# A change to a kernel

A Trainium2 kernel in Tile. Each change is traced through the code before it is run; then its result is given, and at the end why.

## The inputs

From the reference program:

~~~python
D_MODEL = 1024
BATCH = 1
SEQ = 512
DEPTH = 2
HEAD_DIM = 64
SC_WIDTH = 512
SC_TAPS = 3
DA_HEADS = 8
DA_WIDTH = DA_HEADS * HEAD_DIM
DA_PAIRS = ((128, 1), (512, 4), (2048, 16))
CC_WIDTH = 512
CC_TAPS = 31
SB_HEADS = 8
SB_WIDTH = SB_HEADS * HEAD_DIM
BLOCK_Q = 128
D_FF = 2816
FFN_TAPS = 3
REL_BUCKETS = 32
REL_MAX_DIST = 2048
EPS = 1e-6
N_EVEN = (DEPTH + 1) // 2
N_ODD = DEPTH // 2
EVEN_IN = 3 * SC_WIDTH + 3 * DA_WIDTH
EVEN_MIX = SC_WIDTH + DA_WIDTH
ODD_IN = 2 * CC_WIDTH + 3 * SB_WIDTH
ODD_MIX = CC_WIDTH + SB_WIDTH
kernel_name = "hybrid_shortconv_dilated_conformer_stickbreak"
_drawn_inputs = setup_inputs
def setup_inputs(seed: int = 0) -> dict:
    key = jax.random.key(seed)
    ks = jax.random.split(key, 20)
    nrm = lambda k, shape, scale: jax.random.normal(k, shape, jnp.float32) * scale
    return {
        "x": nrm(ks[0], (BATCH, SEQ, D_MODEL), 1.0),
        "norm_g": 1.0 + nrm(ks[1], (DEPTH, 4, D_MODEL), 0.05),
        "rel_bias": nrm(ks[2], (REL_BUCKETS, DA_HEADS), 0.5),
        "w_in_even": nrm(ks[3], (N_EVEN, D_MODEL, EVEN_IN), D_MODEL ** -0.5),
        "w_out_even": nrm(ks[4], (N_EVEN, EVEN_MIX, D_MODEL), EVEN_MIX ** -0.5),
        "w_sc": nrm(ks[5], (N_EVEN, SC_TAPS, SC_WIDTH), SC_TAPS ** -0.5),
        "w_in_odd": nrm(ks[6], (N_ODD, D_MODEL, ODD_IN), D_MODEL ** -0.5),
        "w_out_odd": nrm(ks[7], (N_ODD, ODD_MIX, D_MODEL), ODD_MIX ** -0.5),
        "w_cc": nrm(ks[8], (N_ODD, CC_TAPS, CC_WIDTH), CC_TAPS ** -0.5),
        "b_cc": nrm(ks[9], (N_ODD, CC_WIDTH), 0.02),
        "ln_cc_g": 1.0 + nrm(ks[10], (N_ODD, CC_WIDTH), 0.05),
        "ln_cc_b": nrm(ks[11], (N_ODD, CC_WIDTH), 0.02),
        "w_up": nrm(ks[12], (DEPTH, D_MODEL, 2 * D_FF), D_MODEL ** -0.5),
        "w_ffn_conv": nrm(ks[13], (DEPTH, FFN_TAPS, D_FF), FFN_TAPS ** -0.5),
        "b_ffn_conv": nrm(ks[14], (DEPTH, D_FF), 0.02),
        "w_down": nrm(ks[15], (DEPTH, D_FF, D_MODEL), D_FF ** -0.5),
    }
def setup_inputs(seed=0):
    import zlib
    import numpy as np
    out = dict(_drawn_inputs(seed))
    spreads = {}
    factors = {'b_cc': 3.66, 'ln_cc_b': 7.483, 'b_ffn_conv': 3.616}
    for name, (base, spread) in spreads.items():
        noise = np.random.default_rng([zlib.crc32(name.encode()), seed]).standard_normal(out[name].shape)
        drawn = base * np.exp(spread * noise) if base else spread * noise
        out[name] = __import__('jax').numpy.asarray(drawn.astype(out[name].dtype))
    for name, factor in factors.items():
        out[name] = (out[name] * factor).astype(out[name].dtype)
    return out
~~~

## The kernel

This version passes the check below.

~~~python
import math
from contextlib import ExitStack
import concourse.bass as bass
import concourse.tile as tile
from concourse import mybir
from concourse.masks import make_identity
from concourse._compat import with_exitstack
F32 = mybir.dt.float32
F32R = mybir.dt.float32r
BF16 = mybir.dt.bfloat16
AF = mybir.ActivationFunctionType
ALU = mybir.AluOpType
PSUM = bass.MemoryType.PSUM
DRAM = bass.MemoryType.DRAM
P = 128
S = 512
NT = S // P
D = 1024
KD = D // P
DFF = 2816
NF = DFF // P
ROUNDS = ((0, 8), (8, 7), (15, 7))
NH = 8
HD = 64
EPS = 1e-6
NEG = -1e30
TW = 640
NB_T4 = 25
NB_T2 = 7
NB_RBC = 2
NB_WR = 4
NB_WH = 6
NWARM = 10
NG = 2
NPART = 3
LN_AT = (("a", 4, 0), ("a", 4, 2), ("a", 4, 3), ("a", 5, 2), ("a", 6, 0))
C_AT = 1
Q_EVEN = (2, 1.5, 1.5, 1.5, 1.5, 1.5, 1.5, 1.4)
Q_ODD = (3.5, 3, 1, 1, 1, 1, 1, 1)
PRE_FILL = 6
POOL_CONV = (1, 3)
NB_CP = 2
W_PRE = 0.8
W_UNIT = 1.5
MANUAL = {mybir.EngineType.PE}
VO_NG = 0
VO_SC = VO_NG + 64
VO_CC = VO_SC + 12
VO_BCC = VO_CC + 124
VO_LNG = VO_BCC + 4
VO_LNB = VO_LNG + 4
VO_FC = VO_LNB + 4
VO_FB = VO_FC + 132
VW = VO_FB + 44
@with_exitstack
def trunk_kernel(ctx, tc, xT, vecs, relb, onehot, lnc, maskb,
                 w1e, wve, woe, w1o, wvo, woo, wup, wd0, wd1, wd2, outT):
    nc = tc.nc
    wdn = (wd0, wd1, wd2)
    cpool = ctx.enter_context(tc.tile_pool(name="cpool", bufs=1))
    wpool = ctx.enter_context(tc.tile_pool(name="wpool", bufs=1))
    big = ctx.enter_context(tc.tile_pool(name="big", bufs=1))
    tmp = ctx.enter_context(tc.tile_pool(name="tmp", bufs=1))
    sml = ctx.enter_context(tc.tile_pool(name="sml", bufs=4))
    psd = ctx.enter_context(tc.tile_pool(name="psd", bufs=1, space=PSUM))
    dram = ctx.enter_context(tc.tile_pool(name="dram", bufs=1, space=DRAM))
    cnt = [0]
    last_v = [None]
    def nm(s):
        cnt[0] += 1
        return f"{s}{cnt[0]}"
    def T4(shape=(P, 2, S), dt=F32R, n="t4"):
        return big.tile(list(shape), dt, tag="t4", name=nm(n), bufs=NB_T4)
    def T2(n="t2", shape=(P, S), dt=F32):
        return tmp.tile(list(shape), dt, tag="t2", name=nm(n), bufs=NB_T2)
    def PB(n="ps"):
        return psd.tile([P, S], F32, tag="ps", name=nm(n), bufs=8)
    def SM(n, w=NT):
        return sml.tile([P, w], F32, tag=n, name=nm(n))
    def vc(i):
        return vec[:, i:i + 1]
    HV = ((0, 0, S // 2), (1, S // 2, S))
    warm = cpool.tile([P, S], BF16, name="warm")
    nc.gpsimd.memset(warm, 0.0)
    wps = PB("warm")
    for _ in range(NWARM):
        nc.tensor.matmul(wps, warm[:, 0:P], warm, start=True, stop=True)
    vec = cpool.tile([P, VW], F32, name="vec")
    nc.scalar.dma_start(vec, vecs)
    x_t = [cpool.tile([P, S], F32, name=f"x{k}") for k in range(KD)]
    def load_x(ks):
        for k in ks:
            nc.sync.dma_start(x_t[k], xT[k])
    ident = cpool.tile([P, P], F32, name="ident")
    make_identity(nc, ident)
    identb = cpool.tile([P, P], BF16, name="identb")
    nc.vector.tensor_copy(identb, ident)
    onesd = cpool.tile([P, 1], F32, name="onesd")
    nc.vector.memset(onesd, 1.0 / D)
    onesc = cpool.tile([P, 1], F32, name="onesc")
    nc.vector.memset(onesc, 1.0 / 512)
    mhalf = cpool.tile([P, NT], F32, name="mhalf")
    nc.vector.memset(mhalf, -0.5)
    rb_sb = cpool.tile([32, NH], F32, name="rb_sb")
    nc.gpsimd.dma_start(rb_sb, relb)
    oh_sb = T4((32, TW), F32, "oh")
    nc.gpsimd.dma_start(oh_sb, onehot)
    lc_sb = T4((1, TW), F32, "lc")
    nc.gpsimd.dma_start(lc_sb, lnc)
    one8 = cpool.tile([1, NH], F32, name="one8")
    nc.vector.memset(one8, 1.0)
    mk_sb = cpool.tile([P, P], BF16, name="mk_sb")
    mk_f = T2("mkf", (P, P))
    nc.gpsimd.dma_start(mk_f, maskb)
    nc.vector.tensor_copy(mk_sb, mk_f)
    def wsplit(raw, wh, wl, sl):
        nc.scalar.copy(wh[:, sl], raw[:, sl])
        last_v[0] = nc.vector.tensor_tensor(wl[:, sl], raw[:, sl], wh[:, sl].bitcast(F32), op=ALU.subtract).ins
    def walloc(n):
        raw = wpool.tile([P, n], F32, tag="wr", name=nm("wr"), bufs=NB_WR)
        wh = wpool.tile([P, n], F32R, tag="wh", name=nm("wh"), bufs=NB_WH)
        wl = wpool.tile([P, n], F32R, tag="wl", name=nm("wl"), bufs=NB_WH)
        return raw, wh, wl
    def wchunk(src, n):
        raw, wh, wl = walloc(n)
        nc.sync.dma_start(raw, src)
        wsplit(raw, wh, wl, slice(0, n))
        return wh, wl
    def kview(w):
        return w.rearrange("p (k c) -> p k c", c=P)
    def wtile(src, nk):
        wh, wl = wchunk(src, nk * P)
        return kview(wh), kview(wl)
    def mm3(ps, ah, al, bh, bl, first, last):
        nc.tensor.matmul(ps, ah, bh, start=first, stop=False)
        nc.tensor.matmul(ps, ah, bl, start=False, stop=False)
        nc.tensor.matmul(ps, al, bh, start=False, stop=last)
    def kstep(ps, w, k, r, first, last, c0=0, c1=S):
        mm3(ps[:, c0:c1], w[0][:, k], w[1][:, k], r[:, 0, c0:c1], r[:, 1, c0:c1], first, last)
    def mm_tile(ps, w, rhs, nk, c0=0, c1=S):
        for k in range(nk):
            kstep(ps, w, k, rhs[k], k == 0, k == nk - 1, c0, c1)
    def split(dst_h, dst_l, src):
        nc.scalar.copy(dst_h, src)
        last_v[0] = nc.vector.tensor_tensor(dst_l, src, dst_h.bitcast(F32), op=ALU.subtract).ins
    def col_sum(accs, ones, t0=0, t1=NT):
        ps = PB("st")
        for t in range(t0, t1):
            for i, a in enumerate(accs):
                nc.tensor.matmul(ps[:, t:t + 1], a[:, t * P:(t + 1) * P], ones,
                                 start=(i == 0), stop=(i == len(accs) - 1))
        return ps
    def rsq(col, ps, t0=0, t1=NT):
        c0 = SM("c0")
        nc.vector.tensor_scalar(c0[:, t0:t1], ps[:, t0:t1], EPS, None, ALU.add)
        nc.gpsimd.tensor_tensor(col[:, t0:t1], c0[:, t0:t1], mhalf[:, t0:t1], ALU.pow)
    def bcast(col, t0=0, t1=NT):
        ps = PB("bc")
        for t in range(t0, t1):
            nc.tensor.matmul(ps[:, t * P:(t + 1) * P], col[:, t:t + 1].broadcast_to([P, P]), ident,
                             start=True, stop=True)
        return ps
    def ng(l, i, k):
        return vc(VO_NG + (l * 4 + i) * KD + k)
    def RBC():
        return tmp.tile([P, S], F32, tag="rbc", name=nm("rbc"), bufs=NB_RBC)
    class Norm:
        def __init__(self):
            self.us = [T4(n="u") for _ in range(KD)]
            self.col = SM("col")
            self.bc = RBC()
    def make_u(nr, l, i, k, c0, c1):
        g, u, x = ng(l, i, k), nr.us[k], x_t[k]
        nc.scalar.activation(u[:, 0, c0:c1], x[:, c0:c1], AF.Copy, scale=g)
        nc.vector.scalar_tensor_tensor(u[:, 1, c0:c1], x[:, c0:c1], g, u[:, 0, c0:c1].bitcast(F32),
                                       op0=ALU.mult, op1=ALU.subtract)
    def sqadd(acc, y, k, c0, c1):
        if k == 0:
            nc.scalar.activation(acc[:, c0:c1], y[:, c0:c1], AF.Square)
            return None
        sq = T2("sq")
        nc.scalar.activation(sq[:, c0:c1], y[:, c0:c1], AF.Square)
        nc.vector.tensor_tensor(acc[:, c0:c1], acc[:, c0:c1], sq[:, c0:c1], op=ALU.add)
    def first_stats(nr):
        acc = T2("acc")
        for k in range(KD):
            if k == 0:
                nc.gpsimd.tensor_tensor(acc, x_t[k], x_t[k], op=ALU.mult)
            else:
                sq = T2("sq")
                nc.gpsimd.tensor_tensor(sq, x_t[k], x_t[k], op=ALU.mult)
                nc.gpsimd.tensor_tensor(acc, acc, sq, op=ALU.add)
        r = Stage(nr.col, [acc], onesd, None, nr.bc)
        nr.late = (r.sums, r.cast)
    def first_group(srcs):
        nr = Norm()
        ws = [walloc(KD * P) for _ in srcs]
        hs = (slice(0, KD * P // 2), slice(KD * P // 2, KD * P))
        order = [("x", 0), ("w", 0), ("w", 1), ("x", 1), ("w", 2), ("w", 3), ("x", 2), ("x", 3)]
        for what, i in order:
            if what == "x":
                load_x([i])
                make_u(nr, 0, 0, i, 0, S)
            else:
                nc.sync.dma_start(ws[i][0][:, hs[0]], srcs[i][:, hs[0]])
                wsplit(*ws[i], hs[0])
        for i in range(4):
            nc.sync.dma_start(ws[i][0][:, hs[1]], srcs[i][:, hs[1]])
            load_x([4 + i])
            wsplit(*ws[i], hs[1])
            make_u(nr, 0, 0, 4 + i, 0, S)
        pss = [PB("sg") for _ in srcs]
        group(pss, [(kview(w[1]), kview(w[2])) for w in ws], nr, None)
        first_stats(nr)
        return nr, pss
    def half_x(l, i_post, ys, bc, hv, nr, nxt):
        _, c0, c1 = HV[hv]
        for k in range(KD):
            y, x = ys[k], x_t[k]
            nc.vector.scalar_tensor_tensor(y[:, c0:c1], y[:, c0:c1], ng(l, i_post, k), bc[:, c0:c1],
                                           op0=ALU.mult, op1=ALU.mult)
            nc.gpsimd.tensor_tensor(x[:, c0:c1], x[:, c0:c1], y[:, c0:c1], op=ALU.add)
            if nxt:
                make_u(nr, nxt[0], nxt[1], k, c0, c1)
            else:
                nc.sync.dma_start(outT[k][:, c0:c1], x[:, c0:c1])
    class Stage:
        def __init__(self, col, accs, ones, hv, bc=None):
            self.col, self.accs, self.ones, self.bc = col, accs, ones, bc
            self.t = (0, NT) if hv is None else (HV[hv][1] // P, HV[hv][2] // P)
        def sums(self):
            rsq(self.col, col_sum(self.accs, self.ones, *self.t), *self.t)
        def cast(self):
            pb = bcast(self.col, *self.t)
            if self.bc is not None:
                sl = slice(self.t[0] * P, self.t[1] * P)
                nc.scalar.copy(self.bc[:, sl], pb[:, sl])
            return pb
    def xsq(acc, hv):
        for k in range(KD):
            sqadd(acc, x_t[k], k, *HV[hv][1:])
    def transition(l, i_post, ys, post_half, nxt, srcs):
        ws = [wtile(s, KD) for s in srcs]
        col = SM("pcol")
        nr, acc = Norm(), T2("acc")
        pss = [PB("sg") for _ in srcs]
        box = {}
        a0 = post_half(0, None)
        s0 = Stage(col, a0, onesd, 0)
        a1 = post_half(1, s0.sums)
        s1 = Stage(col, a1, onesd, 1)
        bc0 = s0.cast()
        half_x(l, i_post, ys, bc0, 0, nr, nxt)
        r0, r1 = Stage(nr.col, [acc], onesd, 0, nr.bc), Stage(nr.col, [acc], onesd, 1, nr.bc)
        def second():
            half_x(l, i_post, ys, s1.cast(), 1, nr, nxt)
            xsq(acc, 0)
        group(pss, ws, nr, 0, {1: s1.sums, 4: second})
        group(pss, ws, nr, 1, {4: r0.sums, 7: r0.cast})
        xsq(acc, 1)
        nr.late = (r1.sums, r1.cast)
        return nr, pss
    def finish(l, i_post, ys, post_half):
        col = SM("pcol")
        s0 = Stage(col, post_half(0, None), onesd, 0)
        s1 = Stage(col, post_half(1, s0.sums), onesd, 1)
        half_x(l, i_post, ys, s0.cast(), 0, None, None)
        s1.sums()
        half_x(l, i_post, ys, s1.cast(), 1, None, None)
    def group(pss, ws, nr, hv, hooks={}):
        c0, c1 = (0, S) if hv is None else HV[hv][1:]
        for k in range(KD):
            if k in hooks:
                hooks[k]()
            for ps, w in zip(pss, ws):
                kstep(ps, w, k, nr.us[k], k == 0, k == KD - 1, c0, c1)
    def ytiles():
        ts = [T4((P, 2, S), F32, "y") for _ in range(KD // 2)]
        return [ts[k // 2][:, k % 2] for k in range(KD)]
    def last_proj(wsrc, rhs, nk, evac, ys):
        acc = T2("acc")
        for m in range(KD - NG):
            w = wtile(wsrc[m], nk)
            ps = PB("pp")
            mm_tile(ps, w, rhs, nk)
            evac(m, ps, 0, S)
            sqadd(acc, ys[m], m, 0, S)
        ws = [wtile(wsrc[m], nk) for m in range(KD - NG, KD)]
        pss = [PB("pp") for _ in range(NG)]
        def half(hv, hook):
            _, c0, c1 = HV[hv]
            for i in range(NG):
                mm_tile(pss[i], ws[i], rhs, nk, c0, c1)
                if i == 0 and hook:
                    hook()
                m = KD - NG + i
                evac(m, pss[i], c0, c1)
                if i < NG - 1:
                    sqadd(acc, ys[m], m, c0, c1)
                else:
                    sq = T2("sq")
                    nc.scalar.activation(sq[:, c0:c1], ys[m][:, c0:c1], AF.Square)
                    last = sq
            return [acc, last]
        return half
    def ffn_tile(l, j, pg, pu, bc):
        cw = [vc(VO_FC + (l * NF + j) * 3 + q) for q in range(3)]
        gs = T2("gs")
        nc.vector.tensor_tensor(gs, pg, bc, op=ALU.mult)
        c = T2("c")
        nc.scalar.activation(c, gs, AF.Identity, bias=vc(VO_FB + l * NF + j), scale=cw[2])
        nc.vector.scalar_tensor_tensor(c[:, 1:S], gs[:, 0:S - 1], cw[1], c[:, 1:S],
                                       op0=ALU.mult, op1=ALU.add)
        nc.vector.scalar_tensor_tensor(c[:, 2:S], gs[:, 0:S - 2], cw[0], c[:, 2:S],
                                       op0=ALU.mult, op1=ALU.add)
        nc.scalar.activation(c, c, AF.Silu)
        nc.gpsimd.tensor_tensor(c, c, bc, op=ALU.mult)
        f = T2("f")
        nc.vector.tensor_tensor(f, pu, c, op=ALU.mult)
        a = T4(n="act")
        split(a[:, 0], a[:, 1], f)
        return a
    def ffn(l, nr, pre, ys):
        def up(j, hooks=(None, None)):
            pg, pu = PB("pg"), PB("pu")
            mm_tile(pg, wtile(wup[l, j], KD), nr.us, KD)
            if hooks[0]:
                hooks[0]()
            mm_tile(pu, wtile(wup[l, NF + j], KD), nr.us, KD)
            if hooks[1]:
                hooks[1]()
            return pg, pu
        for r, (j0, nj) in enumerate(ROUNDS):
            acts = []
            for j in range(j0, j0 + nj):
                if j < 2:
                    if j == 0:
                        third = up(2, nr.late)
                    pg, pu = pre[2 * j], pre[2 * j + 1]
                elif j == 2:
                    pg, pu = third
                else:
                    pg, pu = up(j)
                acts.append(ffn_tile(l, j, pg, pu, nr.bc))
            if r < 2:
                for m in range(KD):
                    ps = PB("pp")
                    mm_tile(ps, wtile(wdn[r][l, m], nj), acts, nj)
                    if r == 0:
                        nc.scalar.copy(ys[m], ps)
                    else:
                        nc.vector.tensor_tensor(ys[m], ys[m], ps, op=ALU.add)
        def evac(m, ps, c0, c1):
            nc.vector.tensor_tensor(ys[m][:, c0:c1], ys[m][:, c0:c1], ps[:, c0:c1], op=ALU.add)
        return last_proj(wdn[2][l], acts, ROUNDS[2][1], evac, ys)
    def copy_evac(ys):
        def evac(m, ps, c0, c1):
            nc.scalar.copy(ys[m][:, c0:c1], ps[:, c0:c1])
        return evac
    def proj_steps(src, us, out):
        w = wtile(src, KD)
        ps = PB("pj")
        for k in range(KD):
            kstep(ps, w, k, us[k], k == 0, k == KD - 1)
            yield
        out(ps)
    def v_steps(src, us, col, vs):
        pss = [PB("pv") for _ in range(NT)]
        for q in range(4):
            wh, wl = wchunk(src[q], 1024)
            wh = wh.rearrange("p (k c) -> p k c", c=512)
            wl = wl.rearrange("p (k c) -> p k c", c=512)
            for kk in range(2):
                k = 2 * q + kk
                for t in range(NT):
                    sl = slice(t * P, (t + 1) * P)
                    mm3(pss[t], us[k][:, 0, sl], us[k][:, 1, sl], wh[:, kk], wl[:, kk],
                        k == 0, k == KD - 1)
                    yield
        for t in range(NT):
            v = T4((P, NH, 2, HD), F32R, "v")
            pv = pss[t].rearrange("p (h d) -> p h d", d=HD)
            nc.scalar.activation(v[:, :, 0], pv, AF.Copy, scale=col[:, t:t + 1])
            nc.vector.scalar_tensor_tensor(v[:, :, 1], pv, col[:, t:t + 1], v[:, :, 0].bitcast(F32),
                                           op0=ALU.mult, op1=ALU.subtract)
            vs.append(v.rearrange("p h a d -> p h (a d)"))
    def run_all(g):
        for _ in g:
            pass
    class Filler:
        def __init__(self):
            self.q, self.cur = [], None
        def add(self, g):
            self.q.append(g)
        def take(self, n):
            while n > 0:
                if self.cur is None:
                    if not self.q:
                        return
                    self.cur = self.q.pop(0)
                try:
                    next(self.cur)
                    n -= 1
                except StopIteration:
                    self.cur = None
        def drain(self):
            self.take(1 << 30)
    def qk_evac(ps, bc, scale, dst):
        o = T4(n="qk")
        if bc is None:
            split(o[:, 0], o[:, 1], ps)
        else:
            t = T2("qk")
            if scale is None:
                nc.vector.tensor_tensor(t, ps, bc, op=ALU.mult)
            else:
                nc.vector.scalar_tensor_tensor(t, ps, scale, bc, op0=ALU.mult, op1=ALU.mult)
            split(o[:, 0], o[:, 1], t)
        dst.append(o)
    def PT():
        a, b, c = T4(n="pt"), T4(n="pt"), T4((P, 2, 2, S // 2), n="pt")
        return (a, b), c
    def pt_split(pts, ps, i):
        isl = slice(i * P, (i + 1) * P)
        m = min(i + 1, 2)
        v = ps[:, 0:m * P].rearrange("p (j t) -> p j t", t=P)
        split(pts[0][0][:, 0:m, isl], pts[0][1][:, 0:m, isl], v)
        if i >= 2:
            m = i - 1
            v = ps[:, 2 * P:(i + 1) * P].rearrange("p (j t) -> p j t", t=P)
            csl = slice((i - 2) * P, (i - 1) * P)
            split(pts[1][:, 0, 0:m, csl], pts[1][:, 1, 0:m, csl], v)
    def pt_rhs(pts, j, a):
        if j < 2:
            return pts[0][a][:, j, j * P:S]
        return pts[1][:, a, j - 2, (j - 2) * P:S // 2]
    def attention(steps_a, vs, filler, quota, qks, mix, lag=2, hooks={}):
        pend = []
        state = {}
        def do_b():
            h, i, L = pend.pop(0)
            n = (i + 1) * P
            if i == 0:
                state[h] = PT()
            ps = PB("tp")
            for j in range(i + 1):
                nc.tensor.transpose(out=ps[:, j * P:(j + 1) * P], in_=L[:, j * P:(j + 1) * P], identity=ident)
            pt_split(state[h], ps, i)
        def do_c(h):
            pts = state.pop(h)
            pr, par = divmod(h, 2)
            po = PB("po")
            for j in range(NT):
                for a in range(2):
                    nc.tensor.matmul(po[:, j * P:S], vs[j][:, h], pt_rhs(pts, j, a),
                                     start=(j == 0 and a == 0), stop=(j == NT - 1 and a == 1))
            if par == 0:
                state["y", pr] = T2("yt")
            yt = state["y", pr]
            lo = T2("pvlo")
            nc.scalar.copy(lo[0:HD], po[HD:P])
            nc.vector.tensor_tensor(yt[par * HD:(par + 1) * HD], po[0:HD], lo[0:HD], op=ALU.add)
            if par == 1:
                y = T4(n="yb")
                split(y[:, 0], y[:, 1], yt)
                mix[4 + pr] = y
        seq = []
        units = [(h, i) for h in range(NH) for i in range(NT)]
        for n, (h, i) in enumerate(units):
            seq.append(("a", h, i))
            if n >= lag:
                ph, pi = units[n - lag]
                seq.append(("b", ph, pi))
                if pi == C_AT and ph > 0:
                    seq.append(("c", ph - 1, 0))
        for ph, pi in units[-lag:]:
            seq.append(("b", ph, pi))
        seq.append(("c", NH - 1, 0))
        for op, h, i in seq:
            if (op, h, i) in hooks:
                hooks[op, h, i]()
            if op == "a":
                if h % 2 == 0 and i == 0 and h > 0:
                    while len(qks[h // 2]) < 2:
                        filler.take(1)
                pend.append((h, i, steps_a(h, i, *qks[h // 2])))
            elif op == "b":
                do_b()
            else:
                if h == 0:
                    while len(vs) < NT:
                        filler.take(1)
                do_c(h)
            state["f"] = state.get("f", 0.0) + quota(h, op)
            n = int(state["f"])
            state["f"] -= n
            filler.take(n)
    def mixer_even(nr, pre):
        us, col, bc = nr.us, nr.col, nr.bc
        mix = [None] * KD
        vs = []
        qks = [[] for _ in range(NH // 2)]
        def qk(pr):
            yield from proj_steps(w1e[12 + pr], us, lambda ps: qk_evac(ps, bc, 0.125, qks[pr]))
            yield from proj_steps(w1e[16 + pr], us, lambda ps: qk_evac(ps, bc, None, qks[pr]))
        g = qk(1)
        for hook in nr.late:
            for _ in range(KD // 2):
                next(g)
            hook()
        run_all(g)
        fl = Filler()
        fl.add(v_steps(wve, us, col, vs))
        qk_evac(pre[0], bc, 0.125, qks[0])
        qk_evac(pre[1], bc, None, qks[0])
        zb = dram.tile([NH, P, TW], F32, name="zb")
        zr = dram.tile([NH, TW], F32, name="zr")
        fr = T4((NH, TW), F32, "fr")
        for c0, cn in ((0, 512), (512, TW - 512)):
            ps = PB("fb")
            nc.tensor.matmul(ps[0:NH, 0:cn], rb_sb, oh_sb[:, c0:c0 + cn], start=True, stop=False)
            nc.tensor.matmul(ps[0:NH, 0:cn], one8, lc_sb[:, c0:c0 + cn], start=False, stop=True)
            nc.scalar.copy(fr[:, c0:c0 + cn], ps[0:NH, 0:cn])
        nc.gpsimd.dma_start(zr, fr)
        zs = []
        def load_z(h):
            nc.gpsimd.dma_start(zb[h], zr[h:h + 1].broadcast_to([P, TW]))
            if h % 2 == 0:
                load_z.t = T4((P, 2, S), F32, "zt")
            src = zb[h].rearrange("p w -> (p w)")[P - 1:P - 1 + P * (TW - 1)]
            src = src.rearrange("(p w) -> p w", w=TW - 1)[:, 0:S]
            nc.gpsimd.dma_start(load_z.t[:, h % 2], src)
            zs.append(load_z.t[:, h % 2])
        for h in range(4):
            load_z(h)
        fl.drain()
        def sc(j, given=None):
            st = {}
            def put(name):
                def f(ps):
                    if name == "gb":
                        c = st["c"]
                        nc.gpsimd.tensor_tensor(c, c, bc, op=ALU.mult)
                        ff = T2("scf")
                        nc.vector.tensor_tensor(ff, ps, c, op=ALU.mult)
                        y = T4(n="ya")
                        split(y[:, 0], y[:, 1], ff)
                        mix[j] = y
                        return
                    t = T2(name)
                    nc.vector.tensor_tensor(t, ps, bc, op=ALU.mult)
                    st[name] = t
                    if name == "xa":
                        gc = st["gc"]
                        nc.gpsimd.tensor_tensor(t, t, gc, op=ALU.mult)
                        cw = [vc(VO_SC + j * 3 + q) for q in range(3)]
                        c = T2("scc")
                        nc.scalar.activation(c, t, AF.Copy, scale=cw[2])
                        nc.vector.scalar_tensor_tensor(c[:, 1:S], t[:, 0:S - 1], cw[1], c[:, 1:S],
                                                       op0=ALU.mult, op1=ALU.add)
                        nc.vector.scalar_tensor_tensor(c[:, 2:S], t[:, 0:S - 2], cw[0], c[:, 2:S],
                                                       op0=ALU.mult, op1=ALU.add)
                        st["c"] = c
                return f
            if given:
                put("gc")(given[0])
                put("xa")(given[1])
            else:
                yield from proj_steps(w1e[4 + j], us, put("gc"))
                yield from proj_steps(w1e[8 + j], us, put("xa"))
            yield from proj_steps(w1e[j], us, put("gb"))
        fl.add(sc(0, pre[2:4]))
        for g in (qk(2), sc(1), qk(3), sc(2), sc(3)):
            fl.add(g)
        def step_a(h, i, q, k):
            if i == 0:
                if h >= 2 and h + 2 < NH:
                    load_z(h + 2)
                step_a.mx, step_a.nmx, step_a.den, step_a.rden = SM("mx"), SM("nmx"), SM("den"), SM("rden")
            mx, nmx, den, rden = step_a.mx, step_a.nmx, step_a.den, step_a.rden
            rs = slice((h % 2) * HD, (h % 2 + 1) * HD)
            n = (i + 1) * P
            isl = slice(i * P, n)
            ps = PB("s")
            mm3(ps[:, 0:n], q[rs, 0, isl], q[rs, 1, isl], k[rs, 0, 0:n], k[rs, 1, 0:n], True, True)
            L = T2("L")
            nc.vector.tensor_tensor_reduce(
                out=L[:, 0:n], in0=ps[:, 0:n], in1=zs[h][:, S - n:S], scale=1.0, scalar=-3e38,
                op0=ALU.add, op1=ALU.max, accum_out=mx[:, i:i + 1])
            nc.vector.tensor_scalar(nmx[:, i:i + 1], mx[:, i:i + 1], -1.0, None, ALU.mult)
            nc.scalar.activation(L[:, 0:n], L[:, 0:n], AF.Exp, bias=nmx[:, i:i + 1],
                                 accum_out=den[:, i:i + 1])
            nc.vector.reciprocal(rden[:, i:i + 1], den[:, i:i + 1])
            nc.vector.tensor_scalar(L[:, 0:n], L[:, 0:n], rden[:, i:i + 1], None, ALU.mult)
            return L
        attention(step_a, vs, fl, lambda h, op: Q_EVEN[h], qks, mix)
        fl.drain()
        return mix
    def mixer_odd(nr, pre):
        us, col, bc = nr.us, nr.col, nr.bc
        mix = [None] * KD
        vs = []
        qks = [[] for _ in range(NH // 2)]
        def ga(j, hooks=(None, None), step=None):
            pg, pa = PB("pg"), PB("pa")
            for ps, m, hook in ((pg, 4 + j, hooks[0]), (pa, j, hooks[1])):
                w = wtile(w1o[m], KD)
                for k in range(KD):
                    kstep(ps, w, k, us[k], k == 0, k == KD - 1)
                    if step:
                        step()
                if hook:
                    hook()
            return pg, pa
        ga2 = ga(2, nr.late)
        ones = tmp.tile([P, S], F32, tag="rbc", name="ones", bufs=NB_RBC)
        nc.gpsimd.memset(ones, 1.0)
        scol, ncol = SM("scol"), SM("ncol")
        nc.vector.tensor_scalar(scol, col, 0.125, None, ALU.mult)
        nc.vector.tensor_scalar(ncol, col, -0.125, None, ALU.mult)
        gps = [T4((P, 2, S), F32, "gp") for _ in range(2)]
        ats = [T4((P, 2, S), F32, "ca") for _ in range(2)]
        gp = [gps[j // 2][:, j % 2] for j in range(4)]
        accs = [ats[j // 2][:, j % 2] for j in range(4)]
        def glu(j, pg, pa):
            sg = T2("sg")
            nc.vector.tensor_tensor(sg, pg, bc, op=ALU.mult)
            nc.scalar.activation(sg, sg, AF.Sigmoid)
            g, acc = gp[j], accs[j]
            nc.vector.tensor_tensor(g, pa, bc, op=ALU.mult)
            nc.gpsimd.tensor_tensor(g, g, sg, op=ALU.mult)
            def cw(q):
                return vc(VO_CC + j * 31 + q)
            if j in POOL_CONV:
                nc.scalar.activation(acc, g, AF.Identity, bias=vc(VO_BCC + j), scale=cw(30))
                for d in range(1, 31):
                    pr = tmp.tile([P, S], F32, tag="cp", name=nm("cp"), bufs=NB_CP)
                    nc.scalar.activation(pr[:, 0:S - d], g[:, 0:S - d], AF.Copy, scale=cw(30 - d))
                    nc.gpsimd.tensor_tensor(acc[:, d:S], acc[:, d:S], pr[:, 0:S - d], op=ALU.add)
            else:
                acc = PB("cv")
                ops.extend(conv(acc, g, cw, j))
                ops.append(lambda: nc.vector.tensor_copy(accs[j], acc))
        def conv(acc, g, cw, j):
            def tap0():
                return nc.vector.tensor_scalar(acc, g, cw(30), vc(VO_BCC + j), ALU.mult, ALU.add)
            def tap(d):
                return lambda: nc.vector.scalar_tensor_tensor(acc[:, d:S], g[:, 0:S - d], cw(30 - d),
                                                              acc[:, d:S], op0=ALU.mult, op1=ALU.add)
            return [tap0] + [tap(d) for d in range(1, 31)]
        ops = []
        def weave(n):
            weave.a += n
            while weave.a >= 1 and ops:
                weave.a -= 1
                with tc.issue_after(last_v[0]):
                    ops.pop(0)()
        weave.a = 0.0
        glu(0, pre[0], pre[1])
        glu(1, pre[2], pre[3])
        glu(2, *ga2)
        glu(3, *ga(3, step=lambda: weave(W_PRE)))
        def qk(pr):
            yield from proj_steps(w1o[8 + pr], us, lambda ps: qk_evac(ps, None, None, qks[pr]))
            yield from proj_steps(w1o[12 + pr], us, lambda ps: qk_evac(ps, bc, None, qks[pr]))
        for _ in qk(0):
            weave(W_PRE)
        fl = Filler()
        fl.add(v_steps(wvo, us, col, vs))
        for pr in range(1, NH // 2):
            fl.add(qk(pr))
        def step_a(h, i, q, k):
            rs = slice((h % 2) * HD, (h % 2 + 1) * HD)
            n = (i + 1) * P
            isl = slice(i * P, n)
            ps = PB("z")
            mm3(ps[:, 0:n], q[rs, 0, isl], q[rs, 1, isl], k[rs, 0, 0:n], k[rs, 1, 0:n], True, False)
            nc.tensor.matmul(ps[:, isl], identb, mk_sb, start=False, stop=True)
            b, g = T2("b"), ps
            nc.scalar.activation(b[:, 0:n], ps[:, 0:n], AF.Sigmoid, scale=scol[:, i:i + 1])
            nc.scalar.activation(g[:, 0:n], ps[:, 0:n], AF.Sigmoid, scale=ncol[:, i:i + 1])
            r = g[:, 0:n][:, ::-1]
            nc.vector.tensor_tensor_scan(r, r, ones[:, 0:n], 1.0, ALU.mult, ALU.mult)
            last_v[0] = nc.vector.tensor_tensor(b[:, 0:n - 1], b[:, 0:n - 1], g[:, 1:n], op=ALU.mult).ins
            weave(W_UNIT)
            return b
        def quota(h, op):
            return Q_ODD[h]
        pss, wts = [], []
        def parts():
            wts.extend(wtile(woo[m], KD) for m in range(NPART))
            pss.extend(PB("pp") for m in range(NPART))
            for ks in ((4, 5), (0, 1, 2, 3, 6)):
                for m in range(NPART):
                    for k in ks:
                        while mix[k] is None:
                            yield
                        kstep(pss[m], wts[m], k, mix[k], k == 4, False)
                        yield
        fl.add(parts())
        def total(ts, n):
            t = T2(n)
            nc.gpsimd.tensor_tensor(t, ts[0], ts[1], op=ALU.add)
            nc.gpsimd.tensor_tensor(t, t, ts[2], op=ALU.add)
            nc.gpsimd.tensor_tensor(t, t, ts[3], op=ALU.add)
            return t
        st = {}
        def ln0():
            weave(1000)
            st["a"] = total(accs, "asum")
        def ln1():
            ms = col_sum([st["a"]], onesc)
            st["m"] = SM("mcol")
            nc.vector.tensor_copy(st["m"], ms[:, 0:NT])
        def ln2():
            mbc = bcast(st["m"])
            sqs = []
            for j in range(4):
                nc.vector.tensor_tensor(accs[j], accs[j], mbc, op=ALU.subtract)
                sq = T2("lsq")
                nc.scalar.activation(sq, accs[j], AF.Square)
                sqs.append(sq)
            st["q"] = total(sqs, "qsum")
        def ln3():
            st["r"] = SM("rcol")
            rsq(st["r"], col_sum([st["q"]], onesc))
        def ln4():
            rbc = bcast(st["r"])
            for j in range(4):
                nc.vector.tensor_tensor(accs[j], accs[j], rbc, op=ALU.mult)
                f = T2("lnf")
                nc.scalar.activation(f, accs[j], AF.Silu, bias=vc(VO_LNB + j), scale=vc(VO_LNG + j))
                y = T4(n="yc")
                split(y[:, 0], y[:, 1], f)
                mix[j] = y
        fl.take(PRE_FILL)
        attention(step_a, vs, fl, quota, qks, mix, hooks=dict(zip(LN_AT, (ln0, ln1, ln2, ln3, ln4))))
        fl.drain()
        return mix, pss, wts
    def out_odd(mix, pss, wts, ys):
        acc = T2("acc")
        def done(m, ps):
            nc.scalar.copy(ys[m], ps)
            sqadd(acc, ys[m], m, 0, S)
        for m in (NPART, NPART + 1):
            wts.append(wtile(woo[m], KD))
            pss.append(PB("pp"))
            for k in range(KD - 1):
                kstep(pss[m], wts[m], k, mix[k], k == 0, False)
        for m in range(NPART + 2):
            kstep(pss[m], wts[m], KD - 1, mix[KD - 1], False, True)
            done(m, pss[m])
        for m in range(NPART + 2, KD - NG):
            ps = PB("pp")
            mm_tile(ps, wtile(woo[m], KD), mix, KD)
            done(m, ps)
        ws = [wtile(woo[m], KD) for m in range(KD - NG, KD)]
        pl = [PB("pp") for _ in range(NG)]
        def half(hv, hook):
            _, c0, c1 = HV[hv]
            for i in range(NG):
                m = KD - NG + i
                mm_tile(pl[i], ws[i], mix, KD, c0, c1)
                if i == 0 and hook:
                    hook()
                nc.scalar.copy(ys[m][:, c0:c1], pl[i][:, c0:c1])
                if i < NG - 1:
                    sqadd(acc, ys[m], m, c0, c1)
                else:
                    last = T2("sq")
                    nc.scalar.activation(last[:, c0:c1], ys[m][:, c0:c1], AF.Square)
            return [acc, last]
        return half
    def ffn_srcs(l):
        return [wup[l, 0], wup[l, NF], wup[l, 1], wup[l, NF + 1]]
    ctx.enter_context(tc.manual_schedule(engines=MANUAL))
    with tc.manual_schedule(engines={mybir.EngineType.Activation, mybir.EngineType.DVE}):
        nr, pre = first_group([w1e[m] for m in (12, 16, 4, 8)])
    for l in range(2):
        if l == 0:
            mix = mixer_even(nr, pre)
            ys = ytiles()
            half = last_proj(woe, mix, KD, copy_evac(ys), ys)
        else:
            res = mixer_odd(nr, pre)
            ys = ytiles()
            half = out_odd(*res, ys)
        nr, pre = transition(l, 1, ys, half, (l, 2), ffn_srcs(l))
        ys = ytiles()
        half = ffn(l, nr, pre, ys)
        if l == 0:
            nr, pre = transition(l, 3, ys, half, (1, 0), [w1o[4], w1o[0], w1o[5], w1o[1]])
        else:
            finish(l, 3, ys, half)
def _consts():
    import numpy as np
    w = np.arange(TW)
    d = 511 - w
    dd = np.maximum(d, 1).astype(np.float32)
    big = 16 + (np.log(dd / np.float32(16)) / np.float32(math.log(2048 / 16)) * np.float32(16)).astype(np.int32)
    b = np.where(d < 16, d, np.minimum(big, 31))
    onehot = np.zeros((32, TW), np.float32)
    lnc = np.full((1, TW), NEG, np.float32)
    for i in range(TW):
        if d[i] >= 0:
            onehot[b[i], i] = 1.0
            c = int(d[i] <= 128) + int(d[i] % 4 == 0) + int(d[i] % 16 == 0)
            if c:
                lnc[0, i] = math.log(c)
    r = np.arange(P)
    mask = np.where(r[:, None] <= r[None, :], NEG, 0.0).astype(np.float32)
    return onehot, lnc, mask
def _layout(inputs):
    import numpy as np
    def f(n):
        return np.asarray(inputs[n])
    def mblk(w, k=P):
        kk, m = w.shape[0] // P, w.shape[1] // P
        return w.reshape(kk, P, m, P).transpose(2, 1, 0, 3).reshape(m, P, kk * P)
    def vblk(w):
        return w.reshape(4, 2, P, 512).transpose(0, 2, 1, 3).reshape(4, P, 1024)
    def chan(v):
        return v.reshape(v.shape[0], -1, P).transpose(2, 1, 0)
    a = {}
    a["xT"] = f("x")[0].T.reshape(KD, P, S)
    parts = [f("norm_g").reshape(8 * KD, P).T]
    parts.append(chan(f("w_sc")[0]).reshape(P, -1))
    parts.append(chan(f("w_cc")[0]).reshape(P, -1))
    for n in ("b_cc", "ln_cc_g", "ln_cc_b"):
        parts.append(f(n).reshape(4, P).T)
    parts.append(np.concatenate([chan(f("w_ffn_conv")[l]).reshape(P, -1) for l in range(2)], 1))
    parts.append(f("b_ffn_conv").reshape(2 * NF, P).T)
    a["vecs"] = np.concatenate(parts, 1)
    a["relb"] = f("rel_bias")
    a["onehot"], a["lnc"], a["maskb"] = _consts()
    we = f("w_in_even")[0]
    a["w1e"] = mblk(we[:, :2560])
    a["wve"] = vblk(we[:, 2560:])
    a["woe"] = mblk(f("w_out_even")[0])
    wo = f("w_in_odd")[0]
    a["w1o"] = mblk(wo[:, :2048])
    a["wvo"] = vblk(wo[:, 2048:])
    a["woo"] = mblk(f("w_out_odd")[0])
    wu = f("w_up")
    a["wup"] = np.stack([mblk(wu[l]) for l in range(2)])
    wd = f("w_down")
    for r, (j0, nj) in enumerate(ROUNDS):
        a[f"wd{r}"] = np.stack([mblk(wd[l][j0 * P:(j0 + nj) * P]) for l in range(2)])
    return {n: np.ascontiguousarray(v) for n, v in a.items()}
_ORDER = ["xT", "vecs", "relb", "onehot", "lnc", "maskb", "w1e", "wve", "woe", "w1o", "wvo",
          "woo", "wup", "wd0", "wd1", "wd2"]
def kernel(**inputs):
    import numpy as _np
    import concourse.bacc as _bacc
    import concourse.tile as _tile
    from concourse import mybir as _mybir
    from concourse.bass_utils import run_bass_kernel_spmd as _run
    lay = _layout(inputs)
    nc = _bacc.Bacc("TRN2", target_bir_lowering=False, num_devices=1)
    arrays, args = {}, []
    for name in _ORDER:
        arr = lay[name]
        arrays[f"in_{name}_dram"] = arr
        args.append(nc.dram_tensor(f"in_{name}_dram", arr.shape, _mybir.dt.from_np(arr.dtype),
                                   kind="ExternalInput").ap())
    args.append(nc.dram_tensor("outT_dram", (KD, P, S), F32, kind="ExternalOutput").ap())
    with _tile.TileContext(nc, schedule_with_timeline_sim=True) as tc:
        trunk_kernel(tc, *args)
    r = _run(nc, [arrays], core_ids=[0])
    got = r.results[0]["outT_dram"].reshape(D, S).T
    return _np.ascontiguousarray(got)[None]
~~~

## The check

Each version is built for the chip and then run in the instruction-level simulator with its race detector on. The run must end, and the outputs must be finite and agree with the reference within bounds. A version can fail by a data race, a semaphore race, a deadlock, NaN or inf, wrong values, a read of memory that it has not written, or a refusal by the build. The simulator fills memory that was never written with NaN and refuses most reads of bytes that still belong to an earlier tile. Tile gives a tile its slot at its first write; tiles of one tag take their slots in the order in which the code first writes them, while other ready work may be reordered; a deadlock over slots is found when the kernel is built. The race detector takes semaphore waits and drains, with what follows from them, as order. Queue order serves between TensorE's matmuls and transposes, except in the row-tile case below; on another engine it does not order a compute instruction's write after an earlier compute instruction's read, whatever the distance. It also counts as data races, when nothing orders them, two engines on one PSUM bank and 32-partition quadrant, reads included; two matmuls from different row tiles of one tiling mode into one bank and quadrant; and two Pool instructions in which different Q7 cores both read or both write the same 16 partitions, the cores being counted from each operand's start partition. A wait on an engine's compute instruction covers its earlier compute instructions. Most reads of SBUF or PSUM bytes last written under another tensor's name are refused, padding included.

## Change 1, to the kernel above

~~~diff
--- before.py
+++ after.py
@@ -26,7 +26,7 @@
 NEG = -1e30
 TW = 640
 NB_T4 = 25
-NB_T2 = 7
+NB_T2 = 6
 NB_RBC = 2
 NB_WR = 4
 NB_WH = 6
@@ -39,9 +39,9 @@
 Q_ODD = (3.5, 3, 1, 1, 1, 1, 1, 1)
 PRE_FILL = 6
 POOL_CONV = (1, 3)
-NB_CP = 2
-W_PRE = 0.8
-W_UNIT = 1.5
+NB_CP = 3
+W_PRE = (0.8, 0.45)
+W_UNIT = (1.5, 1.6)
 MANUAL = {mybir.EngineType.PE}
 VO_NG = 0
 VO_SC = VO_NG + 64
@@ -66,6 +66,7 @@
     dram = ctx.enter_context(tc.tile_pool(name="dram", bufs=1, space=DRAM))
     cnt = [0]
     last_v = [None]
+    last_a = [None]
     def nm(s):
         cnt[0] += 1
         return f"{s}{cnt[0]}"
@@ -114,7 +115,7 @@
     nc.gpsimd.dma_start(mk_f, maskb)
     nc.vector.tensor_copy(mk_sb, mk_f)
     def wsplit(raw, wh, wl, sl):
-        nc.scalar.copy(wh[:, sl], raw[:, sl])
+        last_a[0] = nc.scalar.copy(wh[:, sl], raw[:, sl]).ins
         last_v[0] = nc.vector.tensor_tensor(wl[:, sl], raw[:, sl], wh[:, sl].bitcast(F32), op=ALU.subtract).ins
     def walloc(n):
         raw = wpool.tile([P, n], F32, tag="wr", name=nm("wr"), bufs=NB_WR)
@@ -141,7 +142,7 @@
         for k in range(nk):
             kstep(ps, w, k, rhs[k], k == 0, k == nk - 1, c0, c1)
     def split(dst_h, dst_l, src):
-        nc.scalar.copy(dst_h, src)
+        last_a[0] = nc.scalar.copy(dst_h, src).ins
         last_v[0] = nc.vector.tensor_tensor(dst_l, src, dst_h.bitcast(F32), op=ALU.subtract).ins
     def col_sum(accs, ones, t0=0, t1=NT):
         ps = PB("st")
@@ -632,11 +633,7 @@
             def cw(q):
                 return vc(VO_CC + j * 31 + q)
             if j in POOL_CONV:
-                nc.scalar.activation(acc, g, AF.Identity, bias=vc(VO_BCC + j), scale=cw(30))
-                for d in range(1, 31):
-                    pr = tmp.tile([P, S], F32, tag="cp", name=nm("cp"), bufs=NB_CP)
-                    nc.scalar.activation(pr[:, 0:S - d], g[:, 0:S - d], AF.Copy, scale=cw(30 - d))
-                    nc.gpsimd.tensor_tensor(acc[:, d:S], acc[:, d:S], pr[:, 0:S - d], op=ALU.add)
+                aops.extend(conv_act(acc, g, cw, j))
             else:
                 acc = PB("cv")
                 ops.extend(conv(acc, g, cw, j))
@@ -648,14 +645,25 @@
                 return lambda: nc.vector.scalar_tensor_tensor(acc[:, d:S], g[:, 0:S - d], cw(30 - d),
                                                               acc[:, d:S], op0=ALU.mult, op1=ALU.add)
             return [tap0] + [tap(d) for d in range(1, 31)]
-        ops = []
+        def conv_act(acc, g, cw, j):
+            def tap0():
+                nc.scalar.activation(acc, g, AF.Identity, bias=vc(VO_BCC + j), scale=cw(30))
+            def tap(d):
+                def f():
+                    pr = tmp.tile([P, S], F32, tag="cp", name=nm("cp"), bufs=NB_CP)
+                    nc.scalar.activation(pr[:, 0:S - d], g[:, 0:S - d], AF.Copy, scale=cw(30 - d))
+                    nc.gpsimd.tensor_tensor(acc[:, d:S], acc[:, d:S], pr[:, 0:S - d], op=ALU.add)
+                return f
+            return [tap0] + [tap(d) for d in range(1, 31)]
+        ops, aops = [], []
+        due = [0.0, 0.0]
         def weave(n):
-            weave.a += n
-            while weave.a >= 1 and ops:
-                weave.a -= 1
-                with tc.issue_after(last_v[0]):
-                    ops.pop(0)()
-        weave.a = 0.0
+            for i, (q, after) in enumerate(((ops, last_v), (aops, last_a))):
+                due[i] += n[i]
+                while due[i] >= 1 and q:
+                    due[i] -= 1
+                    with tc.issue_after(after[0]):
+                        q.pop(0)()
         glu(0, pre[0], pre[1])
         glu(1, pre[2], pre[3])
         glu(2, *ga2)
@@ -678,7 +686,7 @@
             nc.tensor.matmul(ps[:, isl], identb, mk_sb, start=False, stop=True)
             b, g = T2("b"), ps
             nc.scalar.activation(b[:, 0:n], ps[:, 0:n], AF.Sigmoid, scale=scol[:, i:i + 1])
-            nc.scalar.activation(g[:, 0:n], ps[:, 0:n], AF.Sigmoid, scale=ncol[:, i:i + 1])
+            last_a[0] = nc.scalar.activation(g[:, 0:n], ps[:, 0:n], AF.Sigmoid, scale=ncol[:, i:i + 1]).ins
             r = g[:, 0:n][:, ::-1]
             nc.vector.tensor_tensor_scan(r, r, ones[:, 0:n], 1.0, ALU.mult, ALU.mult)
             last_v[0] = nc.vector.tensor_tensor(b[:, 0:n - 1], b[:, 0:n - 1], g[:, 1:n], op=ALU.mult).ins
@@ -706,7 +714,7 @@
             return t
         st = {}
         def ln0():
-            weave(1000)
+            weave((1000, 1000))
             st["a"] = total(accs, "asum")
         def ln1():
             ms = col_sum([st["a"]], onesc)
~~~

### Trace

Step 1. The diff, hunk by hunk.
- `NB_T2` goes from 7 to 6: tag "t2" has one 2 KiB slot fewer per partition.
- `NB_CP` goes from 2 to 3: tag "cp" has one 2 KiB slot more. `W_PRE` and `W_UNIT` become pairs.
- `last_a` is added, set in `wsplit`, in `split` and at the second Sigmoid of the odd `step_a`.
- `glu`, for j in (1, 3), no longer issues its ScalarE/Pool convolution at once. `aops.extend(conv_act(...))` queues it.
- `conv_act` gives 31 closures per j. `weave` serves `ops` and `aops`, each behind its own instruction.
- `ln0` calls `weave((1000, 1000))`.

Step 2. Space. "t2" loses 2048 bytes per partition and "cp" gains 2048, so the total is unchanged.

Step 3. The queued convolution. Do `total(accs, "asum")` or a tap read bytes not yet written? `tap0` writes all of `acc` before taps 1 to 30. Tap d writes `pr[:, 0:S - d]` and reads exactly that range. `aops` holds 2 x 31 = 62 closures, and `ln0` adds 1000 to each `due`, so both queues are emptied before `total`. Each `conv_act` call binds its own `acc`, `g`, `cw` and `j`. Operands are the removed ones: ScalarE SBUF to SBUF, Pool add in SBUF. This closes on `while due[i] >= 1 and q`.

Step 4. The ordering edges. `issue_after(after[0])` draws an edge to an instruction already traced, on its own engine only. `last_v` entries are all VectorE and `last_a` entries all ScalarE. The edges point backwards in the code, and the Pool add inside a tap gets none. No cycle comes from these edges by themselves, and data order is still tracked by accesses.

Step 5. Does the smaller "t2" tag still suffice? A T2 tile takes its slot at its first write, in code order, and gives it up after its last access. TensorE follows code order, since `MANUAL` contains PE. Other engines may reorder, but T2 first writes may not pass each other. The heaviest place in the odd mixer is `ln2`: four "lsq" tiles and then "qsum".

Step 6. What is held when `ln2` is issued. `LN_AT` puts it before ("a", 4, 3), unit n = 19. With `lag` = 2, the last "b" done is n = 16, so `pend` holds the tiles `b` of (4,1) and (4,2). `C_AT` = 1 puts c(2) after b(3,1) and c(3) after b(4,1). So c(2) has written the `yt` of pair 1, and c(3) has not yet read it. "asum" had its last reader in `ln1`. Held: b(4,1), b(4,2), yt, three slots.

Step 7. The T2 order from there is lsq0, lsq1, lsq2, lsq3, qsum, b(4,3), lo of c(3). lsq0 to lsq2 bring the count to 6, the whole tag. lsq3 needs a free slot. TensorE can go on: the z matmuls of (4,3) write PSUM, then b(4,1) is transposed by `do_b`. `pt_split` writes T4 tiles that head 4 already has. So b(4,1) is released and lsq3 gets its slot.

Step 8. Now held: b(4,2), yt, lsq0, lsq1, lsq2, lsq3, that is 6. `total(sqs, "qsum")` first writes `t = ts[0] + ts[1]` into a seventh tile. The lsq tiles have qsum's adds as readers, so none is released before qsum has a slot. yt is released only after c(3) executes `tensor_tensor(yt..., po, lo...)` and `split`. That needs `lo`, two places behind qsum in the tag order. Only b(4,2) remains.
With 7 slots qsum takes the slot left over here, which agrees with the passing version.

Step 9. Can TensorE reach the transposes of b(4,2)? Its code order after b(4,1) is: the filler step, the `po` matmuls of c(3), the filler step after c(3), the z matmuls of (5,0), the filler step after (5,0), then those transposes. The `po` matmuls read head 3's PT tiles and `vs`, all finished. The question is what the filler issues after c(3).

Step 10. Filler count. Before `parts()` the queue has `v_steps` with 4 x 2 x 4 = 32 yields and three `qk` with 16 each: 80 in total. Taken: `PRE_FILL` 6; head 0 has 9 ops (4 a, 4 b, 1 c) at 3.5, 31.5; head 1 has 9 at 3, 27; head 2 gives 9; head 3 gives 9, c(3) included. Head 4 up to c(3) gives a(4,0) to a(4,3) and b(4,0), b(4,1): 6. The sum is 88.5, so the take after c(3) is step 88. The `while len(...)` loops could only add to it.

Step 11. Steps 81 onward belong to `parts()`. Step 81 does m = 0, k = 4, because `mix[4]` was set by c(1). Steps 82 to 87 find `mix[5]` None and yield with no instruction. c(3) has h = 3, pr = 1, par = 1 and executes `mix[4 + pr] = y`, so `mix[5]` is set in Python. Step 88 therefore issues `kstep(pss[0], wts[0], 5, mix[5], ...)` on TensorE, ahead of (5,0) and of b(4,2)'s transposes.

Step 12. The cycle. That kstep waits for `mix[5]`, which is the split of yt. The split waits for `lo`; `lo` waits for its turn behind qsum; qsum waits for b(4,2) to be released; b(4,2) is released by transposes behind the kstep on TensorE. Nothing outside the loop frees a T2 slot. Freedom on ScalarE, VectorE and Pool does not help, as the tag order and TensorE's order are both fixed.

Step 13. Could PSUM room or an earlier finished lsq break it? PSUM is not the scarce thing: z(4,3), po and pp0 are held, out of 8 banks. An lsq ends only with qsum's adds. Neither opens the loop.

Step 14. Remaining places. In the even mixer T2 is also tight (pending L tiles, yt, lo, and the sc tiles gc, xa and scc). Its count was not run out; trouble there would be of the same kind. No unordered or unwritten access was found in the new closures.

Step 15. Weighing. The woven convolution holds in steps 3 and 4. The lost T2 slot closes a wait cycle at `ln2`/c(3), and it holds on every schedule that the tag order and TensorE's order allow. It should be found when the kernel is built, before any value is computed. The forecast is a deadlock over slots.

Verdict before the run: it deadlocks (chance of passing: 4 in 100).

### Result

The version deadlocked.

~~~text
DeadlockException: Deadlock detected!
Tile wh1209_6983 (needed by I-6986, InstTensorCopy from kernel.py::118) is waiting for a slot of tag 'wh' of pool 'wpool' (bufs=6); all of that tag's slots are held by wh1081_6358, wh1084_6364, wh1087_6370, wh1192_6859, wh1196_6887, wh1205_6949.
Tile wr1222_7008 (needed by I-7011, InstDMACopy from kernel.py::127) is waiting for a slot of tag 'wr' of pool 'wpool' (bufs=4); all of that tag's slots are held by wr1208_6982, wr1211_6988, wr1216_6996, wr1219_7002.
Tile qsum1108_6441 (needed by I-6442, InstTensorTensor from kernel.py::711) is waiting for a slot of tag 't2' of pool 'tmp' (bufs=6); all of that tag's slots are held by b1098_6412, lsq1104_6430, lsq1105_6433, lsq1106_6436, lsq1107_6439, yt1050_6239.
If the tiles on a line above must be live at the same time, raise bufs= for their tag or give some of them another tag.
  line 875, in kernel: with _tile.TileContext(nc, schedule_with_timeline_sim=True) as tc:
~~~

## Trying a fix

Steps 8 and 12 found this: `qsum1108` waits on tag "t2" (bufs=6), held by `b1098`, `yt1050` and lsq1104 to lsq1107. The "wh" and "wr" lines likely only follow. The sum can leave "t2"; seven slots beside three "cp" slots would exceed about 208 KiB, while "cp" is idle after `ln0`.

~~~diff
--- before.py
+++ after.py
@@ -708,5 +708,5 @@
         fl.add(parts())
         def total(ts, n):
-            t = T2(n)
+            t = tmp.tile([P, S], F32, tag="cp", name=nm(n), bufs=NB_CP)
             nc.gpsimd.tensor_tensor(t, ts[0], ts[1], op=ALU.add)
             nc.gpsimd.tensor_tensor(t, t, ts[2], op=ALU.add)
~~~

`ln0` traces every tap before `total`, so both sums find "cp" slots that only finished taps held. Then qsum's adds release the lsq tiles, and b(4,3) and `lo` get theirs. The space total does not move. At `ln4`, two pending b tiles and one yt leave three slots for "lnf", whose tiles are released one by one. The risk is a later tight count or a fault in the woven taps that the deadlock hid; layer 0's similar places were already scheduled. Chance of passing: 87 in 100.

The patched version passed the check.

The run confirms that moving both sums to tag "cp" lets the build finish and that the woven taps pass. The patch cures the fault for the check; it was not run on a chip. It keeps all of the change and gives up only some freedom: each sum now also waits for a "cp" slot last used by a tap or by the other sum. The space arithmetic behind rejecting seven "t2" slots was not tested by this run.

## Why change 1 failed

The rule is the check's: tiles of one tag are first written in the order in which the code writes them, so `lo` cannot overtake `qsum`. The rest comes from the code, where `MANUAL` fixes TensorE's order and puts the transposes behind the kstep on `mix[5]`.

Before the change a seventh "t2" slot took `qsum`, whose adds then freed the `lsq` tiles.

On a chip. The build stops while the instructions are being ordered, so no program exists and nothing reaches a chip.

The trace in hindsight. The forecast was right, and by the real cause. Steps 6 to 8 decided it by predicting the six holders; steps 9 to 12 supply the loop. Recounted: 6 + 31.5 + 27 + 9 + 9 + 6 = 88.5, against 32 + 48 = 80 filler yields before `parts()`, so the take after c(3) does issue the k = 5 kstep.

Step 14 left the even mixer's T2 count open. The patched version passed with `NB_T2 = 6`, so six slots suffice there too.

To carry over. When a change takes one slot from a shared tag, list the tiles live at each burst that allocates several before releasing any, such as the four `lsq` plus `qsum` here. Then check whether each holder's release depends, through data, tag order or a manually ordered engine's queue, on the tile that waits.
